# A change to a kernel

A Trainium2 kernel in Tile. Each change is traced through the code before it is run; then its result is given, and at the end why.

## The inputs

From the reference program:

~~~python
D_MODEL = 1024
BATCH = 1
SEQ = 256
DEPTH = 2
D_MIX = D_MODEL
GLA_HEADS = 4
GLA_DK = 64
GLA_DV = 128
GLA_QK = GLA_HEADS * GLA_DK
GLA_WIDTH = GLA_HEADS * GLA_DV
GLA_LOWRANK = 16
GLA_TAU = 16.0
GLA_CHUNK = 64
SSD_HEADS = 8
SSD_HEADDIM = 64
SSD_WIDTH = SSD_HEADS * SSD_HEADDIM
SSD_GROUPS = 2
SSD_STATE = 64
SSD_BC = SSD_GROUPS * SSD_STATE
SSD_CONV = 4
SSD_CONV_DIM = SSD_WIDTH + 2 * SSD_BC
SSD_CHUNK = 128
D_FF = 3584
N_EXPERTS = 8
TOP_K = 2
EPS = 1e-6
IN_SIZES = (GLA_QK, GLA_QK, GLA_WIDTH, GLA_WIDTH, GLA_LOWRANK,
            SSD_WIDTH, SSD_WIDTH, SSD_BC, SSD_BC, SSD_HEADS)
IN_SPLITS = [int(s) for s in np.cumsum(IN_SIZES)[:-1]]
D_IN_PROJ = int(sum(IN_SIZES))
kernel_name = "hybrid_gla_ssd_adaln_moe_trunk"
~~~

The reference program's inputs, by name, type and shape:

~~~text
x: float32 [1, 256, 1024]
c: float32 [1, 1024]
ada_w: float32 [2, 1024, 6144]
ada_b: float32 [2, 6144]
norm1_w: float32 [2, 1024]
w_in: float32 [2, 1024, 2840]
gla_a_w: float32 [2, 16, 256]
gla_a_b: float32 [2, 256]
gla_norm_w: float32 [2, 128]
conv_w: float32 [2, 4, 768]
conv_b: float32 [2, 768]
dt_bias: float32 [2, 8]
a_log: float32 [2, 8]
d_skip: float32 [2, 8]
ssd_norm_w: float32 [2, 512]
w_out: float32 [2, 1024, 1024]
norm2_w: float32 [2, 1024]
ffn_w_gate: float32 [1, 1024, 3584]
ffn_w_up: float32 [1, 1024, 3584]
ffn_w_down: float32 [1, 3584, 1024]
router_w: float32 [1, 1024, 8]
moe_w_gate: float32 [1, 8, 1024, 3584]
moe_w_up: float32 [1, 8, 1024, 3584]
moe_w_down: float32 [1, 8, 3584, 1024]
final_norm_w: float32 [1024]
~~~

## The kernel

This version passes the check below.

~~~python
from contextlib import ExitStack
import concourse.bass as bass
import concourse.tile as tile
from concourse import mybir
from concourse._compat import with_exitstack
F = mybir.dt.float32
R = mybir.dt.float32r
I32 = mybir.dt.int32
U32 = mybir.dt.uint32
AF = mybir.ActivationFunctionType
OP = mybir.AluOpType
AX = mybir.AxisListType
P = 128
D = 1024
DK = D // P
NL = 2
FF = 3584
FC = 512
NFC = FF // FC
NE = 8
EPS = 1e-6
HP = 1500
def dram(ap, offset, dims):
    return bass.AP(tensor=ap.tensor, offset=ap.offset + offset, ap=dims)
@with_exitstack
def trunk(ctx: ExitStack, tc: tile.TileContext, a: dict, out: bass.AP):
    nc = tc.nc
    pe, dve, act, pool, sp = nc.tensor, nc.vector, nc.scalar, nc.gpsimd, nc.sync
    const = ctx.enter_context(tc.tile_pool(name="const", bufs=1))
    wpool = ctx.enter_context(tc.tile_pool(name="wpool", bufs=3))
    main = ctx.enter_context(tc.tile_pool(name="main", bufs=1))
    psum = ctx.enter_context(tc.tile_pool(name="psum", bufs=1, space=bass.MemoryType.PSUM))
    uid = [0]
    def nm(s):
        uid[0] += 1
        return f"{s}_{uid[0]}"
    def ps_mm():
        return psum.tile([P, 512], F, name=nm("mm"), tag="mm", bufs=3)
    def ps_t():
        return psum.tile([P, 512], F, name=nm("pt"), tag="t", bufs=1)
    def ps_y():
        return psum.tile([P, 2, 512], F, name=nm("y"), tag="y", bufs=2)
    c_rows = const.tile([DK, P], F, name="c_rows")
    sp.dma_start(c_rows, a["c"].rearrange("b (k p) -> (b k) p", p=P))
    x = main.tile([P, 2, D], F, name="x")
    jp = const.tile([P, P], I32, name="jp")
    pool.iota(jp, pattern=[[1, P]], base=0, channel_multiplier=-1)
    iota_s = const.tile([P, P], F, name="iota_s")
    pool.iota(iota_s, pattern=[[1, P]], base=0, channel_multiplier=0, allow_small_or_imprecise_dtypes=True)
    ident = const.tile([P, P], F, name="ident")
    dve.tensor_scalar(ident, jp, 0.0, None, op0=OP.is_equal)
    tri = const.tile([P, P], F, name="tri")
    dve.tensor_scalar(tri, jp, 0.0, None, op0=OP.is_ge)
    stri = const.tile([P, P], F, name="stri")
    dve.tensor_scalar(stri, jp, 0.0, None, op0=OP.is_gt)
    ones = const.tile([P, P], F, name="ones")
    pool.memset(ones, 1.0)
    btri = const.tile([P, P], F, name="btri")
    dve.tensor_scalar(btri, jp, 0.0, 1.0 / 16.0, op0=OP.is_ge, op1=OP.mult)
    dve.memset(btri[0:64, 64:128], 0.0)
    bmask = const.tile([P, P], I32, name="bmask")
    dve.tensor_scalar(bmask, jp, 0.0, None, op0=OP.is_ge)
    dve.memset(bmask[0:64, 64:128], 0)
    mhalf = const.tile([P, 8], F, name="mhalf")
    pool.memset(mhalf, -0.5)
    prow = const.tile([102, P], F, name="prow")
    brow = const.tile([96, P], F, name="brow")
    act.dma_start(brow, a["ada_b"].rearrange("l (s p) -> (l s) p", p=P))
    r0 = 0
    for name, n in (("norm1_w", 16), ("norm2_w", 16), ("gla_norm_w", 2), ("ssd_norm_w", 8), ("conv_b", 12)):
        act.dma_start(prow[r0:r0 + n, :], a[name].rearrange("l (k p) -> (l k) p", p=P))
        r0 += n
    act.dma_start(prow[r0:r0 + 48, :], a["conv_w"].rearrange("l w (k p) -> (l w k) p", p=P))
    dtb = const.tile([P, 3, NL, 8], F, name="dtb")
    for i, name in enumerate(("dt_bias", "a_log", "d_skip")):
        act.dma_start(dtb[:, i], dram(a[name], 0, [[0, P], [8, NL], [1, 8]]))
    gaw = const.tile([17, NL, 256], F, name="gaw")
    act.dma_start(gaw[0:16], a["gla_a_w"].rearrange("l r d -> r l d"))
    act.dma_start(gaw[16:17], a["gla_a_b"].rearrange("l (o d) -> o l d", o=1))
    rw = const.tile([P, DK, NE], F, name="rw")
    act.dma_start(rw, a["router_w"][0].rearrange("(k p) e -> p k e", p=P))
    pt = ps_t()
    pe.transpose(pt[:, :DK], c_rows, ident[:DK, :DK])
    s_col = const.tile([P, DK], F, name="s_col")
    act.activation(s_col, pt[:, :DK], AF.Silu)
    pt = ps_t()
    pe.transpose(pt[:, :102], prow, ident[:102, :102])
    pcol = const.tile([P, 102], F, name="pcol")
    dve.tensor_copy(pcol, pt[:, :102])
    pt = ps_t()
    pe.transpose(pt[:, :96], brow, ident[:96, :96])
    bcol = const.tile([P, 2, 6, DK], F, name="bcol")
    dve.tensor_copy(bcol.rearrange("p l j k -> p (l j k)"), pt[:, :96])
    def pc(base, l, per, k):
        i = base + l * per + k
        return pcol[:, i:i + 1]
    negA = const.tile([P, NL, 8], F, name="negA")
    act.activation(negA, dtb[:, 1], AF.Exp)
    dve.tensor_scalar_mul(negA, negA, -1.0)
    mods = const.tile([P, NL, 6, DK], F, name="mods")
    wide = {}
    def hp():
        return tc.high_priority(offset=HP)
    def raw_tile(view, shape):
        r = wpool.tile([P] + shape, F, name=nm("raw"), tag="raw", bufs=6)
        sp.dma_start(r, view)
        return r
    def halves(view, shape):
        r = raw_tile(view, shape)
        n = shape[0] // 2
        for i in range(2):
            src = r[:, i * n:(i + 1) * n]
            h = wpool.tile([P, n] + shape[1:], R, name=nm("wh"), tag="wh", bufs=4)
            act.activation(h, src, AF.Copy)
            lo = wpool.tile([P, n] + shape[1:], R, name=nm("wl"), tag="wl", bufs=4)
            dve.tensor_tensor(lo, src, h.bitcast(F), op=OP.subtract)
            yield i * n, n, h, lo
    def mm3(ps, xh, xl, wh, wl, start, stop):
        pe.matmul(ps, xh, wh, start=start, stop=False)
        pe.matmul(ps, xl, wh, start=False, stop=False)
        pe.matmul(ps, xh, wl, start=False, stop=stop)
    def ada_tile(l, j, i):
        w = a["ada_w"]
        r = raw_tile(w[l, i * 256:(i + 1) * 256, j * D:(j + 1) * D].rearrange("(k p) n -> p k n", p=P), [2, D])
        if i == 0:
            wide[l, j] = main.tile([P, D], F, name=nm("acc"), tag="adaacc", bufs=1)
        acc = wide[l, j]
        for kk in range(2):
            k = 2 * i + kk
            if k == 0:
                dve.tensor_scalar(acc, r[:, kk], s_col[:, k:k + 1], None, op0=OP.mult)
            else:
                dve.scalar_tensor_tensor(acc, r[:, kk], s_col[:, k:k + 1], acc, op0=OP.mult, op1=OP.add)
        if i == 3:
            p = ps_t()
            for k in range(DK):
                pe.matmul(p[:, k:k + 1], acc[:, k * P:(k + 1) * P], ones[:, 0:1], start=True, stop=True)
            dve.tensor_tensor(mods[:, l, j], p[:, :DK], bcol[:, l, j], op=OP.add)
    ada_order = [(l, j, i) for l in range(NL) for j in range(6) for i in range(4)]
    def ada(n):
        for _ in range(n):
            if ada_order:
                ada_tile(*ada_order.pop(0))
    def row_bcast(col, row=None):
        if row is None:
            row = main.tile([P, D], F, name=nm("row"), tag="row", bufs=1)
        for hf in range(2):
            p = ps_mm()
            for k in range(4):
                kk = hf * 4 + k
                pe.matmul(p[:, k * P:(k + 1) * P], col[:, kk:kk + 1].to_broadcast([P, P]), ident,
                          start=True, stop=True)
            act.activation(row[:, hf * 512:(hf + 1) * 512], p, AF.Copy)
        return row
    def rms_scale(src, t):
        xn = main.tile([P, D], F, name=nm("xn"), tag="xn", bufs=2)
        ss = main.tile([P, 1], F, name=nm("ss"), tag="ss", bufs=2)
        act.activation(xn, src, AF.Square, accum_out=ss)
        r = main.tile([P, 1], F, name=nm("rs"), tag="rs", bufs=2)
        dve.tensor_scalar(r, ss, 1.0 / D, EPS, op0=OP.mult, op1=OP.add)
        pool.tensor_tensor(r, r, mhalf[:, 0:1], op=OP.pow)
        return xn, r
    def split_cols(dst_h, dst_l, src, k, scale, bias):
        tmp = main.tile([P, 256], F, name=nm("sct"), tag="sct", bufs=2)
        if bias is None:
            act.activation(dst_h[:, k], src, AF.Copy, scale=scale)
            dve.tensor_scalar(tmp, src, scale, None, op0=OP.mult)
        else:
            act.activation(dst_h[:, k], src, AF.Identity, scale=scale, bias=bias)
            dve.tensor_scalar(tmp, src, scale, bias, op0=OP.mult, op1=OP.add)
        dve.tensor_tensor(dst_l[:, k], tmp, dst_h[:, k].bitcast(F), op=OP.subtract)
    def new_hT():
        h = main.tile([P, DK, 256], R, name=nm("hTh"), tag="hTh")
        lo = main.tile([P, DK, 256], R, name=nm("hTl"), tag="hTl")
        return h, lo
    def norm_T(l, base, jsc, jsh):
        am = main.tile([P, DK], F, name=nm("am"), tag="am", bufs=2)
        dve.scalar_tensor_tensor(am, mods[:, l, jsc], 1.0, pcol[:, base + l * 8:base + l * 8 + 8],
                                 op0=OP.add, op1=OP.mult)
        xs = []
        for t in range(2):
            xn, r = rms_scale(x[:, t], t)
            dve.tensor_scalar(xn, x[:, t], r, None, op0=OP.mult)
            xs.append(xn)
        hh, hl = new_hT()
        for k0 in range(0, DK, 2):
            p = ps_mm()
            for k in range(2):
                for t in range(2):
                    pe.transpose(p[:, k * 256 + t * P:k * 256 + (t + 1) * P],
                                 xs[t][:, (k0 + k) * P:(k0 + k + 1) * P], ident)
            for k in range(2):
                split_cols(hh, hl, p[:, k * 256:(k + 1) * 256], k0 + k, am[:, k0 + k:k0 + k + 1],
                           mods[:, l, jsh, k0 + k:k0 + k + 1])
        return hh, hl
    def mixer(l, mp):
        zpad_att, s_pad = [], []
        for t in range(2):
            z_t = mp.tile([P, 4, P], F, name=nm("attm"), tag=f"attm{t}")
            pool.memset(z_t, 0.0)
            zpad_att.append(z_t)
        for c in range(3):
            z_t = mp.tile([P, 4, P], F, name=nm("spad"), tag=f"spad{c}")
            pool.memset(z_t, 0.0)
            s_pad.append(z_t)
        s_ssd = mp.tile([P, 512], F, name=nm("sssd"), tag="sssd")
        pool.memset(s_ssd, 0.0)
        with hp():
            hh, hl = norm_T(l, 0, 1, 0)
        W = a["w_in"][l]
        def wview(c0, c1, k0, k1):
            return W[k0 * P:k1 * P, c0:c1].rearrange("(k p) n -> p k n", p=P)
        def tok_group(pss, off, k0, n, wh, wl):
            for t in range(2):
                sl = slice(t * P, (t + 1) * P)
                for k in range(n):
                    kk = k0 + k
                    mm3(pss[t], hh[:, kk, sl], hl[:, kk, sl], wh[:, k, off:off + 512], wl[:, k, off:off + 512],
                        kk == 0, kk == 7)
        def col_group(pss, k0, n, wh, wl):
            for ct, ps in enumerate(pss):
                cs = slice(ct * P, (ct + 1) * P)
                for k in range(n):
                    kk = k0 + k
                    mm3(ps, wh[:, k, cs], wl[:, k, cs], hh[:, kk], hl[:, kk], kk == 0, kk == 7)
        pz = [ps_mm(), ps_mm()]
        palr = ps_t()
        for i in range(2):
            for k0, n, wh, wl in halves(wview(1536, 2064, 4 * i, 4 * i + 4), [4, 528]):
                col_group([palr[:, :256]], 4 * i + k0, n, wh, wl)
                tok_group(pz, 16, 4 * i + k0, n, wh, wl)
            ada(1)
        alrT = mp.tile([17, 256], F, name=nm("alrT"), tag="alrT")
        dve.memset(alrT, 1.0)
        dve.tensor_copy(alrT[0:16, :], palr[0:16, :256])
        sz = mp.tile([P, 2, 512], F, name=nm("sz"), tag="sz")
        for t in range(2):
            act.activation(sz[:, t], pz[t], AF.Silu)
        qkT = mp.tile([P, 4, 256], F, name=nm("qkT"), tag="q4", bufs=2)
        pq = [ps_y(), ps_y()]
        for i in range(2):
            for k0, n, wh, wl in halves(wview(0, 512, 4 * i, 4 * i + 4), [4, 512]):
                col_group([pq[ct // 2][:, ct % 2, :256] for ct in range(4)], 4 * i + k0, n, wh, wl)
            ada(1)
        for j in range(2):
            act.activation(qkT[:, 2 * j:2 * j + 2], pq[j][:, :, :256], AF.Copy)
        with hp():
            pl = ps_t()
            for t in range(2):
                pe.matmul(pl[:, t * 256:(t + 1) * 256], alrT[:, t * P:(t + 1) * P], gaw[:, l], start=True, stop=True)
            la = mp.tile([P, 2, 256], F, name=nm("la"), tag="a2", bufs=3)
            lf = la.rearrange("p t d -> p (t d)")
            act.activation(lf, pl, AF.Abs)
            act.activation(lf, lf, AF.Exp, scale=-1.0)
            act.activation(lf, lf, AF.Ln, bias=ones[:, 0:1])
            dve.scalar_tensor_tensor(lf, pl, 0.0, lf, op0=OP.min, op1=OP.subtract)
            pb = ps_t()
            pbv = pb.rearrange("p (d t) -> p d t", d=2)
            for dt_ in range(2):
                for t in range(2):
                    pe.matmul(pbv[:, dt_, t * P:(t + 1) * P], la[:, t, dt_ * P:(dt_ + 1) * P], btri, start=True, stop=True)
            blast = mp.tile([P, 2, 4], F, name=nm("bl"), tag="bl")
            dve.tensor_copy(blast, pbv[:, :, 63::64])
            eb = mp.tile([P, 2, 256], F, name=nm("eb"), tag="eb")
            act.activation(eb, pbv, AF.Exp)
            enb = mp.tile([P, 2, 256], F, name=nm("enb"), tag="a2", bufs=3)
            act.activation(enb, pbv, AF.Exp, scale=-1.0)
            ktl = mp.tile([P, 2, 256], F, name=nm("ktl"), tag="a2", bufs=3)
            for dt_ in range(2):
                for c in range(3):
                    cs = slice(c * 64, (c + 1) * 64)
                    act.activation(ktl[:, dt_, cs], pbv[:, dt_, cs], AF.Exp, scale=-1.0, bias=blast[:, dt_, c:c + 1])
        xin = mp.tile([P, 6, 259], F, name=nm("xin"), tag="xm", bufs=1)
        pool.memset(xin[:, :, 0:3], 0.0)
        pq = [ps_y(), ps_y()]
        for i in range(2):
            for k0, n, wh, wl in halves(wview(2064, 2576, 4 * i, 4 * i + 4), [4, 512]):
                col_group([pq[ct // 2][:, ct % 2, :256] for ct in range(4)], 4 * i + k0, n, wh, wl)
            ada(1)
        for j in range(2):
            act.activation(xin[:, 2 * j:2 * j + 2, 3:259], pq[j][:, :, :256], AF.Copy)
        pbc = ps_y()
        pdt = [ps_t(), ps_mm()]
        for k0, n, wh, wl in halves(wview(2576, 2840, 0, 8), [8, 264]):
            col_group([pbc[:, ct, :256] for ct in range(2)], k0, n, wh, wl)
            for t in range(2):
                sl = slice(t * P, (t + 1) * P)
                for k in range(n):
                    kk = k0 + k
                    mm3(pdt[t][:, :8], hh[:, kk, sl], hl[:, kk, sl], wh[:, k, 256:264], wl[:, k, 256:264],
                        kk == 0, kk == 7)
        ada(1)
        act.activation(xin[:, 4:6, 3:259], pbc[:, :, :256], AF.Copy)
        dtt = mp.tile([P, 2, 8], F, name=nm("dtt"), tag="dtt")
        dta = mp.tile([P, 2, 8], F, name=nm("dta"), tag="dta")
        for t in range(2):
            dve.tensor_tensor(dtt[:, t], pdt[t][:, :8], dtb[:, 0, l], op=OP.add)
        act.activation(dta, dtt, AF.Abs)
        act.activation(dta, dta, AF.Exp, scale=-1.0)
        act.activation(dta, dta, AF.Ln, bias=ones[:, 0:1])
        dve.scalar_tensor_tensor(dtt, dtt, 0.0, dta, op0=OP.max, op1=OP.add)
        dve.tensor_tensor(dta, dtt, negA[:, l][:, None, :].to_broadcast([P, 2, 8]), op=OP.mult)
        with hp():
            qe = mp.tile([P, 2, 256], F, name=nm("qe"), tag="qe")
            dve.scalar_tensor_tensor(qe, qkT[:, 0:2], 0.125, eb, op0=OP.mult, op1=OP.mult)
            qep = mp.tile([P, 2, 3, P], F, name=nm("qep"), tag="qep")
            pool.memset(qep, 0.0)
            for c in range(1, 4):
                o = (c % 2) * 64
                pool.tensor_copy(qep[:, :, c - 1, o:o + 64], qe[:, :, c * 64:(c + 1) * 64])
            kep = mp.tile([P, 4, 256], F, name=nm("kep"), tag="q4", bufs=2)
            pool.memset(kep, 0.0)
            for b in range(2):
                ps_ = slice(b * 64, (b + 1) * 64)
                dve.tensor_tensor(kep[ps_, b::2, :], qkT[ps_, 2:4], enb[ps_], op=OP.mult)
            dve.tensor_tensor(ktl[:, :, :192], ktl[:, :, :192], qkT[:, 2:4, :192], op=OP.mult)
            for t in range(2):
                p = ps_mm()
                for h in range(4):
                    pe.matmul(p[:, h * P:(h + 1) * P], kep[:, h, t * P:(t + 1) * P], qe[:, h // 2, t * P:(t + 1) * P],
                              start=True, stop=True)
                dve.copy_predicated(zpad_att[t], bmask[:, None, :].to_broadcast([P, 4, P]),
                                    p.rearrange("p (h i) -> p h i", h=4))
            ktt = mp.tile([P, 3, 256], F, name=nm("ktt"), tag="ktt")
            pool.memset(ktt, 0.0)
            p = ps_t()
            for t in range(2):
                n = P if t == 0 else 64
                for dt_ in range(2):
                    pe.transpose(p[:n, t * 256 + dt_ * P:t * 256 + (dt_ + 1) * P], ktl[:, dt_, t * P:t * P + n], ident)
            for c in range(3):
                o = (c % 2) * 64
                act.activation(ktt[o:o + 64, c, :], p[o:o + 64, (c // 2) * 256:(c // 2 + 1) * 256], AF.Copy)
        pv = [ps_mm(), ps_mm()]
        for i in range(2):
            for k0, n, wh, wl in halves(wview(512, 1024, 4 * i, 4 * i + 4), [4, 512]):
                tok_group(pv, 0, 4 * i + k0, n, wh, wl)
            ada(1)
        v = mp.tile([P, 2, 512], F, name=nm("v"), tag="v")
        for t in range(2):
            act.activation(v[:, t], pv[t], AF.Copy)
        with hp():
            xc = mp.tile([P, 6, 256], F, name=nm("xc"), tag="xc")
            cb, cw = 42, 54
            for ct in (4, 5, 0, 1, 2, 3):
                def w_(j):
                    return pcol[:, cw + l * 24 + j * 6 + ct:cw + l * 24 + j * 6 + ct + 1]
                dve.tensor_scalar(xc[:, ct], xin[:, ct, 0:256], w_(0), pc(cb, l, 6, ct), op0=OP.mult, op1=OP.add)
                for j in range(1, 4):
                    dve.scalar_tensor_tensor(xc[:, ct], xin[:, ct, j:j + 256], w_(j), xc[:, ct],
                                             op0=OP.mult, op1=OP.add)
            act.activation(xc[:, 4:6], xc[:, 4:6], AF.Silu)
            act.activation(xc[:, 0:4], xc[:, 0:4], AF.Silu)
            bTp = mp.tile([P, 2, 256], F, name=nm("bTp"), tag="a2", bufs=3)
            pool.memset(bTp, 0.0)
            for g in range(2):
                pool.tensor_copy(bTp[g * 64:(g + 1) * 64, g, :], xc[g * 64:(g + 1) * 64, 4, :])
            cT = xc[:, 5]
            xtok = mp.tile([P, 2, 512], F, name=nm("xtok"), tag="xtok")
            xdt = mp.tile([P, 2, 512], F, name=nm("xdt"), tag="xdt")
            for t in range(2):
                p = ps_mm()
                for ct in range(4):
                    pe.transpose(p[:, ct * P:(ct + 1) * P], xc[:, ct, t * P:(t + 1) * P], ident)
                act.activation(xtok[:, t], p, AF.Copy)
                dve.tensor_tensor(xdt[:, t].rearrange("p (h d) -> p h d", h=8),
                                  p.rearrange("p (h d) -> p h d", h=8),
                                  dtt[:, t, :, None].to_broadcast([P, 8, 64]), op=OP.mult)
            p = ps_t()
            pe.transpose(p[:, :P], xc[:, 4, 0:P], ident)
            btok = mp.tile([P, P], F, name=nm("btok"), tag="btok")
            dve.tensor_copy(btok, p[:, :P])
            pcum = ps_t()
            pe.matmul(pcum[:, :16], tri, dta.rearrange("p t h -> p (t h)"), start=True, stop=True)
            cum = mp.tile([P, 2, 8], F, name=nm("cum"), tag="cum")
            ecum = mp.tile([P, 2, 8], F, name=nm("ecum"), tag="ecum")
            pcv = pcum[:, :16].rearrange("p (t h) -> p t h", t=2)
            dve.tensor_copy(cum, pcv)
            act.activation(ecum, cum, AF.Exp)
        pg = [ps_mm(), ps_mm()]
        for i in range(2):
            for k0, n, wh, wl in halves(wview(1024, 1536, 4 * i, 4 * i + 4), [4, 512]):
                tok_group(pg, 0, 4 * i + k0, n, wh, wl)
        sg = mp.tile([P, 2, 512], F, name=nm("sg"), tag="sg")
        for t in range(2):
            act.activation(sg[:, t], pg[t], AF.Silu)
        with hp():
            mg = mp.tile([P, 2, D], F, name=nm("mg"), tag="xm", bufs=1)
            Wt = {}
            xdl = mp.tile([P, 512], F, name=nm("xdl"), tag="a2", bufs=3)
            for t in range(2):
                ts_ = slice(t * P, (t + 1) * P)
                pG = ps_mm()
                for g in range(2):
                    pe.matmul(pG[:, g * P:(g + 1) * P], bTp[:, g, ts_], xc[:, 5, ts_], start=True, stop=True)
                gm = mp.tile([P, 2, P], F, name=nm("gm"), tag="gm", bufs=1)
                dve.tensor_tensor(gm, pG[:, :256].rearrange("p (g i) -> p g i", g=2),
                                  tri[:, None, :].to_broadcast([P, 2, P]), op=OP.mult)
                pc_ = ps_y()
                pcb = pc_.rearrange("p b (h i) -> p (b h) i", h=4)
                for h in range(8):
                    pe.matmul(pcb[:, h], dta[:, t, h:h + 1].to_broadcast([P, P]), tri, start=True, stop=True)
                ee = mp.tile([P, 8, P], F, name=nm("ee"), tag="q4", bufs=2)
                for h in range(8):
                    dve.tensor_scalar(ee[:, h], pcb[:, h], cum[:, t, h:h + 1], 0.0, op0=OP.subtract, op1=OP.min)
                act.activation(ee, ee, AF.Exp)
                if t == 0:
                    dec = mp.tile([P, 8], F, name=nm("dec"), tag="dec")
                    dve.tensor_tensor(dec, pcb[:, :, 127], cum[:, 0], op=OP.subtract)
                    act.activation(dec, dec, AF.Exp)
                    dve.tensor_tensor(xdl.rearrange("p (h d) -> p h d", h=8),
                                      xdt[:, 0].rearrange("p (h d) -> p h d", h=8),
                                      dec[:, :, None].to_broadcast([P, 8, 64]), op=OP.mult)
                eev = ee.rearrange("p (g h) i -> p g h i", g=2)
                for g in range(2):
                    dve.tensor_tensor(eev[:, g], eev[:, g], gm[:, g, None, :].to_broadcast([P, 4, P]), op=OP.mult)
                Wt[t] = ee
            pst = ps_mm()
            pe.matmul(pst, btok, xdl, start=True, stop=True)
            for g in range(2):
                ps_ = slice(g * 64, (g + 1) * 64)
                act.activation(s_ssd[ps_, g * 256:(g + 1) * 256], pst[ps_, g * 256:(g + 1) * 256], AF.Copy)
            for t in range(2):
                ts_ = slice(t * P, (t + 1) * P)
                py = ps_mm()
                for h in range(8):
                    pe.matmul(py[:, h * 64:(h + 1) * 64], Wt[t][:, h], xdt[:, t, h * 64:(h + 1) * 64],
                              start=True, stop=True)
                yt = mp.tile([P, 512], F, name=nm("yt"), tag="a2", bufs=3)
                dve.tensor_tensor(yt.rearrange("p (h d) -> p h d", h=8), xtok[:, t].rearrange("p (h d) -> p h d", h=8),
                                  dtb[:, 2, l, :, None].to_broadcast([P, 8, 64]), op=OP.mult)
                dve.tensor_tensor(yt, py, yt, op=OP.add)
                if t == 1:
                    pyi = ps_mm()
                    pe.matmul(pyi, xc[:, 5, ts_], s_ssd, start=True, stop=True)
                    yi = mp.tile([P, 512], F, name=nm("yi"), tag="a2", bufs=3)
                    dve.tensor_tensor(yi.rearrange("p (h d) -> p h d", h=8), pyi.rearrange("p (h d) -> p h d", h=8),
                                      ecum[:, 1, :, None].to_broadcast([P, 8, 64]), op=OP.mult)
                    dve.tensor_tensor(yt, yt, yi, op=OP.add)
                dve.tensor_tensor(yt, yt, sz[:, t], op=OP.mult)
                ss = mp.tile([P, 1], F, name=nm("yss"), tag="yss", bufs=2)
                act.activation(mg[:, t, 512:1024], yt, AF.Square, accum_out=ss)
                dve.tensor_scalar(ss, ss, 1.0 / 512, EPS, op0=OP.mult, op1=OP.add)
                pool.tensor_tensor(ss, ss, mhalf[:, 0:1], op=OP.pow)
                dve.tensor_scalar(mg[:, t, 512:1024], yt, ss, None, op0=OP.mult)
            for c in range(3):
                t = c // 2
                p = ps_mm()
                for dt_ in range(2):
                    pe.matmul(p[:, dt_ * 256:(dt_ + 1) * 256], ktt[:, c, dt_ * P:(dt_ + 1) * P],
                              v[:, t, dt_ * 256:(dt_ + 1) * 256], start=True, stop=True)
                for dt_ in range(2):
                    for b in range(2):
                        ps_ = slice(b * 64, (b + 1) * 64)
                        src = p[ps_, dt_ * 256 + b * P:dt_ * 256 + (b + 1) * P]
                        dst = s_pad[c][ps_, 2 * dt_ + b, :]
                        if c == 0:
                            dve.tensor_copy(dst, src)
                        else:
                            dve.scalar_tensor_tensor(dst, s_pad[c - 1][ps_, 2 * dt_ + b, :],
                                                     eb[ps_, dt_, c * 64 + 63:c * 64 + 64], src,
                                                     op0=OP.mult, op1=OP.add)
            for t in range(2):
                po = ps_mm()
                pov = po.rearrange("p (h d) -> p h d", h=4)
                for h in range(4):
                    inter = [c for c in (2 * t, 2 * t + 1) if c > 0]
                    pe.matmul(pov[:, h], zpad_att[t][:, h], v[:, t, h * P:(h + 1) * P], start=True, stop=False)
                    for c in inter:
                        pe.matmul(pov[:, h], qep[:, h // 2, c - 1], s_pad[c - 1][:, h], start=False, stop=c == inter[-1])
                sq = mp.tile([P, 4, P], F, name=nm("sq"), tag="a2", bufs=3)
                so = mp.tile([P, 4], F, name=nm("so"), tag="so", bufs=2)
                act.activation(sq, pov, AF.Square)
                dve.tensor_reduce(so, sq, axis=AX.X, op=OP.add)
                dve.tensor_scalar(so, so, 1.0 / 128, EPS, op0=OP.mult, op1=OP.add)
                pool.tensor_tensor(so, so, mhalf[:, 0:4], op=OP.pow)
                mgv = mg[:, t, 0:512].rearrange("p (h d) -> p h d", h=4)
                dve.tensor_tensor(mgv, pov, so[:, :, None].to_broadcast([P, 4, P]), op=OP.mult)
                dve.tensor_tensor(mg[:, t, 0:512], mg[:, t, 0:512], sg[:, t], op=OP.mult)
            g1 = row_bcast(mods[:, l, 2])
            mh, ml = new_hT()
            for k0 in (4, 6, 0, 2):
                p = ps_mm()
                for k in range(2):
                    for t in range(2):
                        pe.transpose(p[:, k * 256 + t * P:k * 256 + (t + 1) * P],
                                     mg[:, t, (k0 + k) * P:(k0 + k + 1) * P], ident)
                for k in range(2):
                    kk = k0 + k
                    col = pc(32, l, 1, 0) if kk < 4 else pc(34, l, 4, kk - 4)
                    split_cols(mh, ml, p[:, k * 256:(k + 1) * 256], kk, col, None)
        py = [ps_y(), ps_y()]
        for ki, k0 in enumerate((4, 6, 0, 2)):
            wv = a["w_out"][l, k0 * P:(k0 + 2) * P, :].rearrange("(k p) n -> p k n", p=P)
            for k, n, wh, wl in halves(wv, [2, D]):
                for t in range(2):
                    sl = slice(t * P, (t + 1) * P)
                    for hf in range(2):
                        hs = slice(hf * 512, (hf + 1) * 512)
                        mm3(py[t][:, hf], mh[:, k0 + k, sl], ml[:, k0 + k, sl], wh[:, 0, hs], wl[:, 0, hs],
                            ki == 0 and k == 0, ki == 3 and k == 1)
            if ki < 3:
                ada(1)
        with hp():
          for t in range(2):
            tmp = main.tile([P, D], F, name=nm("rt"), tag="xn", bufs=2)
            dve.tensor_tensor(tmp, py[t].rearrange("p b n -> p (b n)"), g1, op=OP.mult)
            dve.tensor_tensor(x[:, t], x[:, t], tmp, op=OP.add)
    def glu_chunks(fp, wg, wu, wd, hh, hl, nt, ys, hook=None):
        pend = None
        n_mm = NFC * 4
        def down(c, th, tl):
            for i in range(2):
                f0 = c * FC + i * 256
                for k, n, wh, wl in halves(wd[f0:f0 + 256, :].rearrange("(k p) n -> p k n", p=P), [2, D]):
                    fs = 2 * i + k
                    for t in range(nt):
                        sl = slice(t * P, (t + 1) * P)
                        for hf in range(2):
                            hs = slice(hf * 512, (hf + 1) * 512)
                            mm3(ys[t][:, hf], th[:, fs, sl], tl[:, fs, sl], wh[:, 0, hs], wl[:, 0, hs],
                                c == 0 and fs == 0, c == NFC - 1 and fs == 3)
        def up_or_gate(w, c):
            pss = [ps_mm() for _ in range(nt)]
            for i in range(2):
                wv = w[i * 512:(i + 1) * 512, c * FC:(c + 1) * FC].rearrange("(k p) n -> p k n", p=P)
                for k0, n, wh, wl in halves(wv, [4, FC]):
                    for t in range(nt):
                        sl = slice(t * P, (t + 1) * P)
                        for k in range(n):
                            kk = 4 * i + k0 + k
                            mm3(pss[t], hh[:, kk, sl], hl[:, kk, sl], wh[:, k], wl[:, k], kk == 0, kk == 7)
            return pss
        def transp(hs):
            th = fp.tile([P, 4, nt * P], R, name=nm("fth"), tag="fth", bufs=2)
            tl = fp.tile([P, 4, nt * P], R, name=nm("ftl"), tag="ftl", bufs=2)
            for t in range(nt):
                p = ps_t()
                for k in range(4):
                    pe.transpose(p[:, k * P:(k + 1) * P], hs[t][:, k * P:(k + 1) * P], ident)
                pv = p.rearrange("p (k t) -> p k t", k=4)
                sl = slice(t * P, (t + 1) * P)
                act.activation(th[:, :, sl], pv, AF.Copy)
                dve.tensor_tensor(tl[:, :, sl], pv, th[:, :, sl].bitcast(F), op=OP.subtract)
            return th, tl
        for c in range(NFC):
            pg = up_or_gate(wg, c)
            sgs = []
            for t in range(nt):
                s = fp.tile([P, FC], F, name=nm("fsg"), tag="fsg", bufs=3)
                act.activation(s, pg[t], AF.Silu)
                sgs.append(s)
            if pend is not None:
                tt = transp(pend)
            pu = up_or_gate(wu, c)
            for t in range(nt):
                dve.tensor_tensor(sgs[t], pu[t], sgs[t], op=OP.mult)
            if pend is not None:
                down(c - 1, *tt)
            pend = sgs
            if hook:
                hook(c)
        tt = transp(pend)
        down(NFC - 1, *tt)
    def moe(mo):
        l = 1
        am = main.tile([P, DK], F, name=nm("am"), tag="am", bufs=2)
        dve.scalar_tensor_tensor(am, mods[:, l, 4], 1.0, pcol[:, 16 + l * 8:16 + l * 8 + 8], op0=OP.add, op1=OP.mult)
        arow = row_bcast(am, mo.tile([P, D], F, name="arow", tag="yh", bufs=1))
        srow = row_bcast(mods[:, l, 3], mo.tile([P, D], F, name="srow", tag="yl", bufs=1))
        hh = mo.tile([P, 2, D], R, name="hh")
        hl = mo.tile([P, 2, D], R, name="hl")
        plg = ps_t()
        for t in range(2):
            h2, r = rms_scale(x[:, t], t)
            dve.scalar_tensor_tensor(h2, x[:, t], r, arow, op0=OP.mult, op1=OP.mult)
            dve.tensor_tensor(h2, h2, srow, op=OP.add)
            h2T = mo.tile([P, DK, P], F, name=nm("h2T"), tag="xg0", bufs=2)
            p = ps_y()
            pv = p.rearrange("p b (k t) -> p (b k) t", k=4)
            for k in range(DK):
                pe.transpose(pv[:, k], h2[:, k * P:(k + 1) * P], ident)
            act.activation(h2T, pv, AF.Copy)
            act.activation(hh[:, t], h2, AF.Copy)
            dve.tensor_tensor(hl[:, t], h2, hh[:, t].bitcast(F), op=OP.subtract)
            for k in range(DK):
                pe.matmul(plg[:, t * 8:(t + 1) * 8], h2T[:, k], rw[:, k], start=k == 0, stop=k == 7)
        lg = mo.tile([P, 2, 8], F, name="lg")
        dve.tensor_copy(lg, plg[:, :16].rearrange("p (t e) -> p t e", t=2))
        mx = mo.tile([P, 2, 8], F, name="mx")
        ix = mo.tile([P, 2, 8], U32, name="ix")
        ixf = mo.tile([P, 2, 8], F, name="ixf")
        oh = mo.tile([P, 2, 2, 8], F, name="oh")
        pr = mo.tile([P, 2, 2], F, name="pr")
        m = mo.tile([P, 2, 8], F, name="m")
        gates = mo.tile([P, 2, 8], F, name="gates")
        for t in range(2):
            dve.max(mx[:, t], lg[:, t])
            dve.max_index(ix[:, t], mx[:, t], lg[:, t])
        dve.tensor_copy(ixf, ix)
        for t in range(2):
            dve.tensor_tensor(pr[:, t, 1:2], mx[:, t, 1:2], mx[:, t, 0:1], op=OP.subtract)
        act.activation(pr[:, :, 1:2], pr[:, :, 1:2], AF.Exp)
        dve.tensor_scalar(pr[:, :, 0:1], pr[:, :, 1:2], 1.0, None, op0=OP.add)
        dve.reciprocal(pr[:, :, 0:1], pr[:, :, 0:1])
        dve.tensor_tensor(pr[:, :, 1:2], pr[:, :, 1:2], pr[:, :, 0:1], op=OP.mult)
        for t in range(2):
            for j in range(2):
                dve.tensor_scalar(oh[:, t, j], iota_s[:, :8], ixf[:, t, j:j + 1], None, op0=OP.is_equal)
            dve.tensor_tensor(m[:, t], oh[:, t, 0], oh[:, t, 1], op=OP.add)
            dve.tensor_scalar(gates[:, t], oh[:, t, 0], pr[:, t, 0:1], None, op0=OP.mult)
            dve.scalar_tensor_tensor(gates[:, t], oh[:, t, 1], pr[:, t, 1:2], gates[:, t], op0=OP.mult, op1=OP.add)
        pos = mo.tile([P, 2, 8], F, name="pos")
        pp = ps_t()
        pe.matmul(pp[:, 0:8], stri, m[:, 0], start=True, stop=True)
        pe.matmul(pp[:, 8:16], stri, m[:, 1], start=True, stop=False)
        pe.matmul(pp[:, 8:16], ones, m[:, 0], start=False, stop=True)
        pe.matmul(pp[:, 16:24], ones, m[:, 0], start=True, stop=False)
        pe.matmul(pp[:, 16:24], ones, m[:, 1], start=False, stop=True)
        dve.tensor_copy(pos, pp[:, 0:16].rearrange("p (t e) -> p t e", t=2))
        cnt = mo.tile([P, 8], F, name="cnt")
        dve.tensor_copy(cnt, pp[:, 16:24])
        cmx = mo.tile([P, 1], F, name="cmx")
        dve.tensor_reduce(cmx, cnt, axis=AX.X, op=OP.max)
        cmi = mo.tile([P, 1], I32, name="cmi")
        dve.tensor_scalar(cmi, cmx, float(-P), 0.0, op0=OP.add, op1=OP.max)
        acc = mo.tile([P, 2, D], F, name="acc")
        g2 = row_bcast(mods[:, l, 5])
        fnw = mo.tile([P, D], F, name="fnw")
        pool.dma_start(fnw, dram(a["final_norm_w"], 0, [[0, P], [1, D]]))
        def gather(e, base, fp):
            pm = mo.tile([P, 2, P], R, name=nm("pm"), tag="pm", bufs=2)
            sl = mo.tile([P, 2], F, name=nm("sl"), tag="sl", bufs=2)
            dve.tensor_scalar(sl, pos[:, :, e], float(-base), None, op0=OP.add)
            for t in range(2):
                dve.tensor_scalar(pm[:, t], iota_s, sl[:, t:t + 1], m[:, t, e:e + 1], op0=OP.is_equal, op1=OP.mult)
            pT = mo.tile([P, 2, P], R, name=nm("pT"), tag="pT", bufs=2)
            p = ps_t()
            for t in range(2):
                pe.transpose(p[:, t * P:(t + 1) * P], pm[:, t].bitcast(F), ident)
            dve.tensor_copy(pT, p[:, :256].rearrange("p (t s) -> p t s", t=2))
            res = []
            for i, src in enumerate((hh, hl)):
                g = mo.tile([P, DK, P], R, name=nm("xg"), tag=f"xg{i}", bufs=2)
                for hf in range(2):
                    p = ps_mm()
                    for k in range(4):
                        kk = hf * 4 + k
                        for t in range(2):
                            pe.matmul(p[:, k * P:(k + 1) * P], src[:, t, kk * P:(kk + 1) * P], pm[:, t],
                                      start=t == 0, stop=t == 1)
                    act.activation(g[:, hf * 4:hf * 4 + 4], p.rearrange("p (k s) -> p k s", k=4), AF.Copy)
                res.append(g)
            return pT, res[0], res[1]
        def combine(e, pT, y, first):
            yh = mo.tile([P, D], R, name=nm("yh"), tag="yh")
            yl = mo.tile([P, D], R, name=nm("yl"), tag="yl")
            yv = y.rearrange("p b n -> p (b n)")
            act.activation(yh, yv, AF.Copy)
            dve.tensor_tensor(yl, yv, yh.bitcast(F), op=OP.subtract)
            for t in range(2):
                for hf in range(2):
                    hs = slice(hf * 512, (hf + 1) * 512)
                    p = ps_mm()
                    pe.matmul(p, pT[:, t], yh[:, hs], start=True, stop=False)
                    pe.matmul(p, pT[:, t], yl[:, hs], start=False, stop=True)
                    if first:
                        dve.tensor_scalar(acc[:, t, hs], p, gates[:, t, e:e + 1], None, op0=OP.mult)
                    else:
                        dve.scalar_tensor_tensor(acc[:, t, hs], p, gates[:, t, e:e + 1], acc[:, t, hs],
                                                 op0=OP.mult, op1=OP.add)
        wg, wu, wd = a["moe_w_gate"][0], a["moe_w_up"][0], a["moe_w_down"][0]
        nxt = [gather(0, 0, False)]
        prev = None
        for e in range(NE):
            cur = nxt[0]
            y = ps_y()
            def hook(c):
                if c == 1 and prev is not None:
                    combine(*prev)
                if c == 4 and e + 1 < NE:
                    nxt[0] = gather(e + 1, 0, False)
            glu_chunks(mo, wg[e], wu[e], wd[e], cur[1], cur[2], 1, [y], hook)
            prev = (e, cur[0], y, e == 0)
        combine(*prev)
        over = nc.values_load(cmi[0:1, 0:1], min_val=0, max_val=P)
        with tc.If(over > 0):
            for e in range(NE):
                pT, gh, gl = gather(e, P, False)
                y = ps_y()
                glu_chunks(mo, wg[e], wu[e], wd[e], gh, gl, 1, [y])
                combine(e, pT, y, False)
        for t in range(2):
            for hf in range(2):
                hs = slice(hf * 512, (hf + 1) * 512)
                dve.tensor_tensor(acc[:, t, hs], acc[:, t, hs], g2[:, hs], op=OP.mult)
                dve.tensor_tensor(x[:, t, hs], x[:, t, hs], acc[:, t, hs], op=OP.add)
            xn, r = rms_scale(x[:, t], t)
            dve.scalar_tensor_tensor(xn, x[:, t], r, fnw, op0=OP.mult, op1=OP.mult)
            sp.dma_start(out[0, t * P:(t + 1) * P, :], xn)
    ada(4)
    for t in range(2):
        sp.dma_start(x[:, t, :], a["x"][0, t * P:(t + 1) * P, :])
    ada(4)
    with tc.tile_pool(name="mix0", bufs=1) as mp:
        mixer(0, mp)
    with hp():
        hh, hl = norm_T(0, 16, 4, 3)
    ys = [ps_y(), ps_y()]
    def dhook(c):
        ada(4)
    with tc.tile_pool(name="ffn", bufs=1) as fp:
        glu_chunks(fp, a["ffn_w_gate"][0], a["ffn_w_up"][0], a["ffn_w_down"][0], hh, hl, 2, ys, dhook)
    with hp():
        g2 = row_bcast(mods[:, 0, 5])
        for t in range(2):
            tmp = main.tile([P, D], F, name=nm("xn"), tag="xn", bufs=2)
            dve.tensor_tensor(tmp, ys[t].rearrange("p b n -> p (b n)"), g2, op=OP.mult)
            dve.tensor_tensor(x[:, t], x[:, t], tmp, op=OP.add)
    with tc.tile_pool(name="mix1", bufs=1) as mp:
        mixer(1, mp)
    ada(99)
    with tc.tile_pool(name="moe", bufs=1) as mo:
        moe(mo)
_INS = ["x", "c", "ada_w", "ada_b", "norm1_w", "w_in", "gla_a_w", "gla_a_b", "gla_norm_w", "conv_w", "conv_b",
        "dt_bias", "a_log", "d_skip", "ssd_norm_w", "w_out", "norm2_w", "ffn_w_gate", "ffn_w_up", "ffn_w_down",
        "router_w", "moe_w_gate", "moe_w_up", "moe_w_down", "final_norm_w"]
def kernel(**inputs):
    import numpy as np
    import concourse.bacc as bacc
    from concourse.bass_utils import run_bass_kernel_spmd
    nc = bacc.Bacc("TRN2", target_bir_lowering=False, num_devices=1)
    arrays, aps = {}, {}
    for name in _INS:
        v = np.ascontiguousarray(inputs[name])
        arrays["in_" + name] = v
        aps[name] = nc.dram_tensor("in_" + name, v.shape, mybir.dt.from_np(v.dtype), kind="ExternalInput").ap()
    o = nc.dram_tensor("out_0", (1, 256, D), F, kind="ExternalOutput").ap()
    with tile.TileContext(nc) as tc:
        trunk(tc, aps, o)
    r = run_bass_kernel_spmd(nc, [arrays], core_ids=[0])
    return r.results[0]["out_0"]
~~~

## The check

Each version is built for the chip and then run in the instruction-level simulator with its race detector on. The run must end, and the outputs must be finite and agree with the reference within bounds. A version can fail by a data race, a semaphore race, a deadlock, NaN or inf, wrong values, a read of memory that it has not written, or a refusal by the build. The simulator fills memory that was never written with NaN and refuses most reads of bytes that still belong to an earlier tile. Tile gives a tile its slot at its first write; tiles of one tag take their slots in the order in which the code first writes them, while other ready work may be reordered; a deadlock over slots is found when the kernel is built.

## Change 1, to the kernel above

~~~diff
--- before.py
+++ after.py
@@ -43,6 +43,8 @@
     c_rows = const.tile([DK, P], F, name="c_rows")
     sp.dma_start(c_rows, a["c"].rearrange("b (k p) -> (b k) p", p=P))
     x = main.tile([P, 2, D], F, name="x")
+    for t in range(2):
+        act.dma_start(x[:, t, :], a["x"][0, t * P:(t + 1) * P, :])
     jp = const.tile([P, P], I32, name="jp")
     pool.iota(jp, pattern=[[1, P]], base=0, channel_multiplier=-1)
     iota_s = const.tile([P, P], F, name="iota_s")
@@ -65,20 +67,20 @@
     pool.memset(mhalf, -0.5)
     prow = const.tile([102, P], F, name="prow")
     brow = const.tile([96, P], F, name="brow")
-    act.dma_start(brow, a["ada_b"].rearrange("l (s p) -> (l s) p", p=P))
+    pool.dma_start(brow, a["ada_b"].rearrange("l (s p) -> (l s) p", p=P))
     r0 = 0
     for name, n in (("norm1_w", 16), ("norm2_w", 16), ("gla_norm_w", 2), ("ssd_norm_w", 8), ("conv_b", 12)):
-        act.dma_start(prow[r0:r0 + n, :], a[name].rearrange("l (k p) -> (l k) p", p=P))
+        pool.dma_start(prow[r0:r0 + n, :], a[name].rearrange("l (k p) -> (l k) p", p=P))
         r0 += n
-    act.dma_start(prow[r0:r0 + 48, :], a["conv_w"].rearrange("l w (k p) -> (l w k) p", p=P))
+    pool.dma_start(prow[r0:r0 + 48, :], a["conv_w"].rearrange("l w (k p) -> (l w k) p", p=P))
     dtb = const.tile([P, 3, NL, 8], F, name="dtb")
     for i, name in enumerate(("dt_bias", "a_log", "d_skip")):
-        act.dma_start(dtb[:, i], dram(a[name], 0, [[0, P], [8, NL], [1, 8]]))
+        pool.dma_start(dtb[:, i], dram(a[name], 0, [[0, P], [8, NL], [1, 8]]))
     gaw = const.tile([17, NL, 256], F, name="gaw")
-    act.dma_start(gaw[0:16], a["gla_a_w"].rearrange("l r d -> r l d"))
-    act.dma_start(gaw[16:17], a["gla_a_b"].rearrange("l (o d) -> o l d", o=1))
+    pool.dma_start(gaw[0:16], a["gla_a_w"].rearrange("l r d -> r l d"))
+    pool.dma_start(gaw[16:17], a["gla_a_b"].rearrange("l (o d) -> o l d", o=1))
     rw = const.tile([P, DK, NE], F, name="rw")
-    act.dma_start(rw, a["router_w"][0].rearrange("(k p) e -> p k e", p=P))
+    pool.dma_start(rw, a["router_w"][0].rearrange("(k p) e -> p k e", p=P))
     pt = ps_t()
     pe.transpose(pt[:, :DK], c_rows, ident[:DK, :DK])
     s_col = const.tile([P, DK], F, name="s_col")
@@ -94,9 +96,6 @@
     def pc(base, l, per, k):
         i = base + l * per + k
         return pcol[:, i:i + 1]
-    negA = const.tile([P, NL, 8], F, name="negA")
-    act.activation(negA, dtb[:, 1], AF.Exp)
-    dve.tensor_scalar_mul(negA, negA, -1.0)
     mods = const.tile([P, NL, 6, DK], F, name="mods")
     wide = {}
     def hp():
@@ -136,7 +135,26 @@
             for k in range(DK):
                 pe.matmul(p[:, k:k + 1], acc[:, k * P:(k + 1) * P], ones[:, 0:1], start=True, stop=True)
             dve.tensor_tensor(mods[:, l, j], p[:, :DK], bcol[:, l, j], op=OP.add)
-    ada_order = [(l, j, i) for l in range(NL) for j in range(6) for i in range(4)]
+    def ada_half(l, j, hf):
+        w = a["ada_w"]
+        if hf == 0:
+            wide[l, j] = main.tile([P, 2, 512], F, name=nm("acch"), tag=("adaacc", "row")[j], bufs=1)
+        acc = wide[l, j][:, hf]
+        c0 = j * D + hf * 512
+        for i in range(2):
+            r = raw_tile(w[l, i * 512:(i + 1) * 512, c0:c0 + 512].rearrange("(k p) n -> p k n", p=P), [4, 512])
+            for kk in range(4):
+                k = 4 * i + kk
+                if k == 0:
+                    dve.tensor_scalar(acc, r[:, kk], s_col[:, k:k + 1], None, op0=OP.mult)
+                else:
+                    dve.scalar_tensor_tensor(acc, r[:, kk], s_col[:, k:k + 1], acc, op0=OP.mult, op1=OP.add)
+        p = ps_t()
+        for k in range(4):
+            pe.matmul(p[:, k:k + 1], acc[:, k * P:(k + 1) * P], ones[:, 0:1], start=True, stop=True)
+        ks = slice(4 * hf, 4 * hf + 4)
+        dve.tensor_tensor(mods[:, l, j, ks], p[:, :4], bcol[:, l, j, ks], op=OP.add)
+    ada_order = [(l, j, i) for l in range(NL) for j in range(6) for i in range(4)][8:]
     def ada(n):
         for _ in range(n):
             if ada_order:
@@ -164,35 +182,37 @@
         tmp = main.tile([P, 256], F, name=nm("sct"), tag="sct", bufs=2)
         if bias is None:
             act.activation(dst_h[:, k], src, AF.Copy, scale=scale)
-            dve.tensor_scalar(tmp, src, scale, None, op0=OP.mult)
+            act.activation(tmp, src, AF.Copy, scale=scale)
         else:
             act.activation(dst_h[:, k], src, AF.Identity, scale=scale, bias=bias)
-            dve.tensor_scalar(tmp, src, scale, bias, op0=OP.mult, op1=OP.add)
+            act.activation(tmp, src, AF.Identity, scale=scale, bias=bias)
         dve.tensor_tensor(dst_l[:, k], tmp, dst_h[:, k].bitcast(F), op=OP.subtract)
     def new_hT():
         h = main.tile([P, DK, 256], R, name=nm("hTh"), tag="hTh")
         lo = main.tile([P, DK, 256], R, name=nm("hTl"), tag="hTl")
         return h, lo
-    def norm_T(l, base, jsc, jsh):
-        am = main.tile([P, DK], F, name=nm("am"), tag="am", bufs=2)
-        dve.scalar_tensor_tensor(am, mods[:, l, jsc], 1.0, pcol[:, base + l * 8:base + l * 8 + 8],
-                                 op0=OP.add, op1=OP.mult)
+    def norm_x():
         xs = []
         for t in range(2):
             xn, r = rms_scale(x[:, t], t)
             dve.tensor_scalar(xn, x[:, t], r, None, op0=OP.mult)
             xs.append(xn)
-        hh, hl = new_hT()
-        for k0 in range(0, DK, 2):
-            p = ps_mm()
+        return xs
+    def norm_T(xs, hh, hl, l, base, jsc, jsh, hf, ps):
+        am = main.tile([P, 4], F, name=nm("amh"), tag="amh", bufs=2)
+        b0 = base + l * 8 + 4 * hf
+        dve.scalar_tensor_tensor(am, mods[:, l, jsc, 4 * hf:4 * hf + 4], 1.0, pcol[:, b0:b0 + 4],
+                                 op0=OP.add, op1=OP.mult)
+        for k0 in range(4 * hf, 4 * hf + 4, 2):
+            p = ps()
             for k in range(2):
                 for t in range(2):
                     pe.transpose(p[:, k * 256 + t * P:k * 256 + (t + 1) * P],
                                  xs[t][:, (k0 + k) * P:(k0 + k + 1) * P], ident)
             for k in range(2):
-                split_cols(hh, hl, p[:, k * 256:(k + 1) * 256], k0 + k, am[:, k0 + k:k0 + k + 1],
-                           mods[:, l, jsh, k0 + k:k0 + k + 1])
-        return hh, hl
+                kk = k0 + k
+                split_cols(hh, hl, p[:, k * 256:(k + 1) * 256], kk, am[:, kk - 4 * hf:kk - 4 * hf + 1],
+                           mods[:, l, jsh, kk:kk + 1])
     def mixer(l, mp):
         zpad_att, s_pad = [], []
         for t in range(2):
@@ -205,8 +225,6 @@
             s_pad.append(z_t)
         s_ssd = mp.tile([P, 512], F, name=nm("sssd"), tag="sssd")
         pool.memset(s_ssd, 0.0)
-        with hp():
-            hh, hl = norm_T(l, 0, 1, 0)
         W = a["w_in"][l]
         def wview(c0, c1, k0, k1):
             return W[k0 * P:k1 * P, c0:c1].rearrange("(k p) n -> p k n", p=P)
@@ -223,13 +241,26 @@
                 for k in range(n):
                     kk = k0 + k
                     mm3(ps, wh[:, k, cs], wl[:, k, cs], hh[:, kk], hl[:, kk], kk == 0, kk == 7)
-        pz = [ps_mm(), ps_mm()]
-        palr = ps_t()
+        with hp():
+            xs = norm_x()
+            hh, hl = new_hT()
         for i in range(2):
+            if l == 0:
+                with hp():
+                    ada_half(0, 0, i)
+                    ada_half(0, 1, i)
+            with hp():
+                norm_T(xs, hh, hl, l, 0, 1, 0, i, ps_t if i else ps_mm)
+            if i == 0:
+                pz = [ps_mm(), ps_mm()]
+                palr = ps_mm()
+                pq = [ps_y(), ps_y()]
             for k0, n, wh, wl in halves(wview(1536, 2064, 4 * i, 4 * i + 4), [4, 528]):
                 col_group([palr[:, :256]], 4 * i + k0, n, wh, wl)
                 tok_group(pz, 16, 4 * i + k0, n, wh, wl)
-            ada(1)
+            for k0, n, wh, wl in halves(wview(0, 512, 4 * i, 4 * i + 4), [4, 512]):
+                col_group([pq[ct // 2][:, ct % 2, :256] for ct in range(4)], 4 * i + k0, n, wh, wl)
+        ada(3)
         alrT = mp.tile([17, 256], F, name=nm("alrT"), tag="alrT")
         dve.memset(alrT, 1.0)
         dve.tensor_copy(alrT[0:16, :], palr[0:16, :256])
@@ -237,11 +268,6 @@
         for t in range(2):
             act.activation(sz[:, t], pz[t], AF.Silu)
         qkT = mp.tile([P, 4, 256], F, name=nm("qkT"), tag="q4", bufs=2)
-        pq = [ps_y(), ps_y()]
-        for i in range(2):
-            for k0, n, wh, wl in halves(wview(0, 512, 4 * i, 4 * i + 4), [4, 512]):
-                col_group([pq[ct // 2][:, ct % 2, :256] for ct in range(4)], 4 * i + k0, n, wh, wl)
-            ada(1)
         for j in range(2):
             act.activation(qkT[:, 2 * j:2 * j + 2], pq[j][:, :, :256], AF.Copy)
         with hp():
@@ -295,11 +321,14 @@
         dta = mp.tile([P, 2, 8], F, name=nm("dta"), tag="dta")
         for t in range(2):
             dve.tensor_tensor(dtt[:, t], pdt[t][:, :8], dtb[:, 0, l], op=OP.add)
+        negA = mp.tile([P, 8], F, name=nm("negA"), tag="negA")
+        act.activation(negA, dtb[:, 1, l], AF.Exp)
+        dve.tensor_scalar_mul(negA, negA, -1.0)
         act.activation(dta, dtt, AF.Abs)
         act.activation(dta, dta, AF.Exp, scale=-1.0)
         act.activation(dta, dta, AF.Ln, bias=ones[:, 0:1])
         dve.scalar_tensor_tensor(dtt, dtt, 0.0, dta, op0=OP.max, op1=OP.add)
-        dve.tensor_tensor(dta, dtt, negA[:, l][:, None, :].to_broadcast([P, 2, 8]), op=OP.mult)
+        dve.tensor_tensor(dta, dtt, negA[:, None, :].to_broadcast([P, 2, 8]), op=OP.mult)
         with hp():
             qe = mp.tile([P, 2, 256], F, name=nm("qe"), tag="qe")
             dve.scalar_tensor_tensor(qe, qkT[:, 0:2], 0.125, eb, op0=OP.mult, op1=OP.mult)
@@ -345,7 +374,7 @@
             for ct in (4, 5, 0, 1, 2, 3):
                 def w_(j):
                     return pcol[:, cw + l * 24 + j * 6 + ct:cw + l * 24 + j * 6 + ct + 1]
-                dve.tensor_scalar(xc[:, ct], xin[:, ct, 0:256], w_(0), pc(cb, l, 6, ct), op0=OP.mult, op1=OP.add)
+                act.activation(xc[:, ct], xin[:, ct, 0:256], AF.Identity, scale=w_(0), bias=pc(cb, l, 6, ct))
                 for j in range(1, 4):
                     dve.scalar_tensor_tensor(xc[:, ct], xin[:, ct, j:j + 256], w_(j), xc[:, ct],
                                              op0=OP.mult, op1=OP.add)
@@ -402,8 +431,8 @@
                     pe.matmul(pcb[:, h], dta[:, t, h:h + 1].to_broadcast([P, P]), tri, start=True, stop=True)
                 ee = mp.tile([P, 8, P], F, name=nm("ee"), tag="q4", bufs=2)
                 for h in range(8):
-                    dve.tensor_scalar(ee[:, h], pcb[:, h], cum[:, t, h:h + 1], 0.0, op0=OP.subtract, op1=OP.min)
-                act.activation(ee, ee, AF.Exp)
+                    act.activation(ee[:, h], pcb[:, h], AF.Relu, scale=-1.0, bias=cum[:, t, h:h + 1])
+                act.activation(ee, ee, AF.Exp, scale=-1.0)
                 if t == 0:
                     dec = mp.tile([P, 8], F, name=nm("dec"), tag="dec")
                     dve.tensor_tensor(dec, pcb[:, :, 127], cum[:, 0], op=OP.subtract)
@@ -499,8 +528,7 @@
                         hs = slice(hf * 512, (hf + 1) * 512)
                         mm3(py[t][:, hf], mh[:, k0 + k, sl], ml[:, k0 + k, sl], wh[:, 0, hs], wl[:, 0, hs],
                             ki == 0 and k == 0, ki == 3 and k == 1)
-            if ki < 3:
-                ada(1)
+            ada(1)
         with hp():
           for t in range(2):
             tmp = main.tile([P, D], F, name=nm("rt"), tag="xn", bufs=2)
@@ -698,14 +726,13 @@
             xn, r = rms_scale(x[:, t], t)
             dve.scalar_tensor_tensor(xn, x[:, t], r, fnw, op0=OP.mult, op1=OP.mult)
             sp.dma_start(out[0, t * P:(t + 1) * P, :], xn)
-    ada(4)
-    for t in range(2):
-        sp.dma_start(x[:, t, :], a["x"][0, t * P:(t + 1) * P, :])
-    ada(4)
     with tc.tile_pool(name="mix0", bufs=1) as mp:
         mixer(0, mp)
     with hp():
-        hh, hl = norm_T(0, 16, 4, 3)
+        xs = norm_x()
+        hh, hl = new_hT()
+        for i in range(2):
+            norm_T(xs, hh, hl, 0, 16, 4, 3, i, ps_mm)
     ys = [ps_y(), ps_y()]
     def dhook(c):
         ada(4)
~~~

### Trace

1. Hunks in order.
- `x` loads move to the top, on the ACT queue.
- The loads of `brow`, `prow`, `dtb`, `gaw`, `rw` move from `act` to `pool`.
- The `const` tile `negA` is removed.
- New `ada_half`: tags `adaacc`/`row`, `raw`, PSUM `t`. `ada_order` loses its first 8 entries.
- `split_cols`: `tmp` is now written by ACT.
- `norm_T` splits into `norm_x` and a half-wise `norm_T`; new tag `amh`; the PSUM maker becomes an argument.
- Mixer head: merged loop; `palr` moves from `t` to `mm`; `pq` is created earlier; `ada(3)`.
- `negA` is formed per layer in `mp`.
- First conv tap moves to ACT; `ee` uses Relu and Exp on ACT.
- `ada(1)` runs on all four `ki`.
- Tail: both `ada(4)` removed; the FFN norm uses the new functions.

2. DMA moves. All are fp32 to fp32, DRAM to SBUF, with no transpose and no PSUM side. The Trainium skill, DMA: Bandwidth & Descriptors, ties only transposes to the hardware descriptor path, so GpSimd can issue these. Descriptor counts: `dtb[:, i]` has 128 runs of 64 B; `rw` has 128×8 = 1024 runs of 32 B, 64 per engine, the largest. Tile generates the waits for the readers (`pe.transpose(..., prow, ...)`, `bcol`, `negA`). `x` is fully written by two loads before `norm_x`.

3. `ada_half` values. For `hf`, `c0 = j*1024 + hf*512`; i=0 takes rows 0..511 (k=0..3), i=1 rows 512..1023 (k=4..7), each times `s_col[:, k]`. The ones-matmul of `acc[:, k*128:(k+1)*128]` gives column `hf*512 + k*128 + p`, which is `mods[:, l, j, 4hf+k]`, matching `bcol[:, l, j, ks]`. Four single matmuls, each `start=True, stop=True`, go to disjoint columns; nothing accumulates. The dropped entries `[:8]` are (0,0,0..3) and (0,1,0..3), exactly what the four `ada_half` calls replace.

4. Slots of `acch`. `[P,2,512]` fp32 is 4096 B, equal to `[P, D]`. The (0,0) tile holds `adaacc` from i=0 to its matmuls at i=1. The next `adaacc` tile is (0,2), first written in `ada(3)` after the loop. The (0,1) tile holds `row` likewise; the next `row` tile is `g1`, far later. Both releases precede the next first write in code.

5. Is each `mods` slice written before its first read? The list now holds 40 entries: 16 of layer 0 (j=2..5), 24 of layer 1.
- Mixer 0: `ada(3)`, x-group 2, bc 1, v-group 2 gives 8, so (0,2) and (0,3) are done before `row_bcast(mods[:, l, 2])`.
- `w_out` loop: 4 more, 12 total, finishing (0,4). The FFN norm reads jsc=4, jsh=3: both written. The old count was 7 + 3 + … = 12 after the first 8 as well (2+2+2+1+2+3).
- FFN hook: 7×4 = 28, total 40, list empty. `mods[:, 0, 5]` and all of layer 1 are written before use.
- `norm_T(..., hf=i)` at l=0 reads `mods[:, 0, 1, 4i:4i+4]` and `mods[:, 0, 0, kk]`, kk in 4i..4i+3, written by the two `ada_half` calls just above.

6. `norm_T` indices. hf=0: k0=0,2; hf=1: k0=4,6. `b0 = base + 8l + 4hf` matches the old slice. `am[:, kk-4hf]` spans 0..3. The weight groups at trip i use `kk = 4i + k0 + k` in 4i..4i+3, the `hh`/`hl` chunks just written.

7. PSUM slots in the merged loop. Tags are `mm` 3 banks, `t` 1, `y` 4: still 8.
- i=0: four... two `ada_half` calls use `t` one after the other. `norm_T` takes two `mm` tiles, released after `split_cols`, which depends only on `xs`, `am`, `mods`.
- Then `palr`, `pz[0]`, `pz[1]` are first written in that order and fill all 3 `mm` slots until after the loop. Two of them wait for the norm tiles, which do not depend on them.
- i=1: could anything need a fourth `mm`? `ps_t if i else ps_mm` picks `t`; `ada_half` also uses `t`. Four `t` tiles are written in sequence, each read and freed by DVE/ACT work that needs no held bank.
- `pq` holds both `y` slots; earlier `y` tiles (`py` of the mixer or `ys`) are released by the residual add that `norm_x` needs anyway.
- After the loop, `ada(3)` pops (0,2,0..2), no PSUM. `alrT`, `sz`, `qkT` free all five tiles. No cycle forms.

8. Accumulation groups. `palr[:, :256]`, each `pz[t]`, and each `pq[ct//2][:, ct%2, :256]` sit in their own bank, start at kk=0 and stop at kk=7. The Trainium skill, PSUM — Partial Sum Buffer, says a start clears bits only in its own bank, so the `t` transposes and ones-matmuls between the halves leave these open groups intact.

9. SBUF rings. `raw` (6): at i=1 the order is four `ada_half` loads, then two weight loads; each consumer needs only earlier tiles. `wh`/`wl` (4): i=0 uses exactly four, consumed by matmuls needing only half 0. At i=1 the `wh` copies wait on those, while the `split_cols` of half 1 precede them in code. `xn` (2): both `xs` live until the half-1 transposes; the next `xn` tile is `rt` at the mixer's end. At l=1, `xs` needs the FFN's two `tmp` tiles freed, and they are freed by the adds into `x` that `norm_x` reads. `hTh`/`hTl` (1): first write in `split_cols`, after the previous holder's last matmul.

10. New ACT operands. `act.activation(tmp, src, AF.Copy, scale=scale)` reads PSUM and writes fp32 SBUF with a `[P,1]` scale; Identity takes pointer scale and bias. The Trainium skill, ScalarE: Activation LUTs, gives `func(scale*in + bias)` with per-partition pointers, so `tmp` holds the fp32 value and `tmp - dst_h` stays the low part. Conv: `xin*w_(0) + bias`, same as before.

11. `ee`. Old: exp(min(pcb − cum, 0)). New: relu(cum − pcb) = −min(pcb − cum, 0), then `Exp` with scale −1: identical, argument ≤ 0, finite. ACT now reads `pc_` while DVE reads `pcb[:, :, 127]` for `dec`; both are accesses of one tile, which Tile's bank tracker serializes per bank.

12. `negA`. `dtb[:, 1, l]` is `[P, 8]` of `a_log`, written in step 2's loads; the finished `negA` is read only by the `dta` multiply. Space: +16 B class for `amh`, `negA` moved; small.

13. Weighing. No fault was followed to a failure. The riskiest new part is the mixer head holding all three `mm` and both `y` slots across trip i=1, closed by `ps_t if i else ps_mm`. The residual risk is a slot cycle from reordering under `hp()`, and then a build limit on the moved DMAs. The forecast is a pass.

Verdict before the run: it passes the check (chance of passing: 80 in 100).

### Result

The version passed the check.

## Why change 1 passed

A near version deadlocked:

~~~text
DeadlockException: Deadlock detected!
Tile pt_50_341 (needed by I-342, InstMatmult from kernel.py::154) is waiting for a slot of tag 't' of pool 'psum' (bufs=1); all of that tag's slots are held by pt_20_156.
Tile mm_58_380 (needed by I-381, InstMatmult from kernel.py::210) is waiting for a slot of tag 'mm' of pool 'psum' (bufs=3); all of that tag's slots are held by mm_18_154, mm_19_155, mm_55_367.
Tile acc_72_499 (needed by I-500, InstTensorScalarPtr from kernel.py::130) is waiting for a slot of tag 'adaacc' of pool 'main' (bufs=1); all of that tag's slots are held by acch_23_159.
[cut]
~~~

From that version to this one:

~~~diff
--- before.py
+++ after.py
@@ -199,5 +199,5 @@
             xs.append(xn)
         return xs
-    def norm_T(xs, hh, hl, l, base, jsc, jsh, hf):
+    def norm_T(xs, hh, hl, l, base, jsc, jsh, hf, ps):
         am = main.tile([P, 4], F, name=nm("amh"), tag="amh", bufs=2)
         b0 = base + l * 8 + 4 * hf
@@ -205,5 +205,5 @@
                                  op0=OP.add, op1=OP.mult)
         for k0 in range(4 * hf, 4 * hf + 4, 2):
-            p = ps_mm()
+            p = ps()
             for k in range(2):
                 for t in range(2):
@@ -245,7 +245,4 @@
             xs = norm_x()
             hh, hl = new_hT()
-        pz = [ps_mm(), ps_mm()]
-        palr = ps_t()
-        pq = [ps_y(), ps_y()]
         for i in range(2):
             if l == 0:
@@ -254,5 +251,9 @@
                     ada_half(0, 1, i)
             with hp():
-                norm_T(xs, hh, hl, l, 0, 1, 0, i)
+                norm_T(xs, hh, hl, l, 0, 1, 0, i, ps_t if i else ps_mm)
+            if i == 0:
+                pz = [ps_mm(), ps_mm()]
+                palr = ps_mm()
+                pq = [ps_y(), ps_y()]
             for k0, n, wh, wl in halves(wview(1536, 2064, 4 * i, 4 * i + 4), [4, 528]):
                 col_group([palr[:, :256]], 4 * i + k0, n, wh, wl)
@@ -260,5 +261,5 @@
             for k0, n, wh, wl in halves(wview(0, 512, 4 * i, 4 * i + 4), [4, 512]):
                 col_group([pq[ct // 2][:, ct % 2, :256] for ct in range(4)], 4 * i + k0, n, wh, wl)
-        ada(2)
+        ada(3)
         alrT = mp.tile([17, 256], F, name=nm("alrT"), tag="alrT")
         dve.memset(alrT, 1.0)
@@ -528,6 +529,5 @@
                         mm3(py[t][:, hf], mh[:, k0 + k, sl], ml[:, k0 + k, sl], wh[:, 0, hs], wl[:, 0, hs],
                             ki == 0 and k == 0, ki == 3 and k == 1)
-            if ki < 3:
-                ada(1)
+            ada(1)
         with hp():
           for t in range(2):
@@ -733,5 +733,5 @@
         hh, hl = new_hT()
         for i in range(2):
-            norm_T(xs, hh, hl, 0, 16, 4, 3, i)
+            norm_T(xs, hh, hl, 0, 16, 4, 3, i, ps_mm)
     ys = [ps_y(), ps_y()]
     def dhook(c):
~~~

The weak place is PSUM slot use in the merged mixer loop. `palr`, `pz` and `pq` are first written at `i == 0` and stay held until `kk == 7`, which needs the `hh`/`hl` chunks made at `i == 1`. The rule comes from the code's `bufs` and the message: work that a held accumulator needs must have a slot it does not hold.

The near version had `palr = ps_t()`, and tag `t` has one slot. Counting `nm()` calls makes `pt_20_156` `palr` and `pt_50_341` the tile of `ada_half(0, 0, 1)`. That tile yields half 1 of `mods[:, 0, 0]`, `split_cols` needs it, and `palr` needs those chunks to stop: a cycle. The other lines follow. `mm_55_367` is stuck in `split_cols`, so `mm_58_380` waits behind it and the two `pz` tiles. `acch_23_159` is never released. Found at build, this gives no program.

`palr = ps_mm()` frees `t`. It also fills all 3 `mm` slots, so `ps_t if i else ps_mm` is needed for the half-1 transposes (its absence: not run). The original kernel's `palr = ps_t()` was safe because the norm finished first and the two `ada(1)` tiles in that loop used no PSUM. The pass settles nothing about the chip.

The trace in hindsight. The forecast was right. Step 7 decided it: the three `mm` slots go to `palr` and `pz`, and the four `t` tiles at i=1 (layer 0) free in turn. Step 13 credited only `ps_t if i else ps_mm`; the near run shows `palr = ps_mm()` is the line that removes the cycle on `t`.

Step 5 leaves one sum unfinished, though its total is right: "7 + 3 + … = 12". The old count was 9 + 3 = 12, as its own bracket shows.

Step 11 rested on Tile's bank tracking, which is not in the printed code; the run reported no race. The result settles both doubts of step 13: no slot cycle under `hp()`, no build refusal of the moved DMAs.

To carry over. When a change interleaves the producer of later K chunks with PSUM accumulators that stay open across the loop, list per tag which slots the open accumulators hold, and check that every tile the producer needs comes from a tag with a slot left free.
